# A change to a kernel

A Trainium2 kernel in raw Bass. Each change is traced through the code before it is run; then its result is given, and at the end why.

## The inputs

From the reference program:

~~~python
D_MODEL = 1024
BATCH = 1
SEQ = 512
DEPTH = 2
N_MEM = 256
A_HEADS = 8
A_HEAD_DIM = 64
A_WIDTH = A_HEADS * A_HEAD_DIM
KV_RANK = 128
IDX_HEADS = 8
IDX_DIM = 32
TOPK_MAX = 256
Q_BLOCK = 128
POOL_WINDOWS = (2, 4, 8, 16)
N_POOL_GROUPS = 4
POOL_GROUP = 64
POOL_WIDTH = N_POOL_GROUPS * POOL_GROUP
C_HEADS = 4
C_HEAD_DIM = 64
C_WIDTH = C_HEADS * C_HEAD_DIM
N_BRANCH = 3
REL_BUCKETS = 32
REL_MAX_DIST = 128
D_FF = 2816
EPS = 1e-6
NEG = -1e30
IN_SPLITS = (A_WIDTH, KV_RANK, IDX_HEADS * IDX_DIM, IDX_DIM, IDX_HEADS,
             POOL_WIDTH, C_WIDTH, N_BRANCH * D_MODEL)
IN_WIDTH = sum(IN_SPLITS)
kernel_name = "hybrid_dsa_pool_memattn_macaron"
_drawn_inputs = setup_inputs
def setup_inputs(seed: int = 0) -> dict:
    key = jax.random.key(seed)
    ks = jax.random.split(key, 24)
    f32 = jnp.float32
    L = DEPTH
    def nrm(k, shape, fan_in):
        return jax.random.normal(k, shape, f32) * fan_in ** -0.5
    def gain(k, shape):
        return 1.0 + 0.05 * jax.random.normal(k, shape, f32)
    return {
        "x": jax.random.normal(ks[0], (BATCH, SEQ, D_MODEL), f32),
        "mem": jax.random.normal(ks[1], (BATCH, N_MEM, D_MODEL), f32),
        "rel_bias": 0.5 * jax.random.normal(ks[2], (REL_BUCKETS, A_HEADS), f32),
        "ffn1_norm": gain(ks[3], (L, D_MODEL)),
        "ffn1_w_in": nrm(ks[4], (L, D_MODEL, 2 * D_FF), D_MODEL),
        "ffn1_w_out": nrm(ks[5], (L, D_FF, D_MODEL), D_FF),
        "mix_norm": gain(ks[6], (L, D_MODEL)),
        "w_in": nrm(ks[7], (L, D_MODEL, IN_WIDTH), D_MODEL),
        "kv_norm": gain(ks[8], (L, KV_RANK)),
        "w_uk": nrm(ks[9], (L, KV_RANK, A_HEADS, A_HEAD_DIM), KV_RANK),
        "w_uv": nrm(ks[10], (L, KV_RANK, A_HEADS, A_HEAD_DIM), KV_RANK),
        "w_pool": nrm(ks[11], (L, N_POOL_GROUPS, POOL_GROUP, POOL_GROUP), POOL_GROUP),
        "pool_scale": gain(ks[12], (L, POOL_WIDTH)),
        "mem_norm": gain(ks[13], (L, D_MODEL)),
        "w_mem_kv": nrm(ks[14], (L, D_MODEL, 2 * C_WIDTH), D_MODEL),
        "w_branch_a": nrm(ks[15], (L, A_WIDTH, D_MODEL), A_WIDTH),
        "w_branch_b": nrm(ks[16], (L, POOL_WIDTH, D_MODEL), POOL_WIDTH),
        "w_branch_c": nrm(ks[17], (L, C_WIDTH, D_MODEL), C_WIDTH),
        "w_out": nrm(ks[18], (L, D_MODEL, D_MODEL), D_MODEL),
        "ffn2_norm": gain(ks[19], (L, D_MODEL)),
        "ffn2_w_in": nrm(ks[20], (L, D_MODEL, 2 * D_FF), D_MODEL),
        "ffn2_w_out": nrm(ks[21], (L, D_FF, D_MODEL), D_FF),
        "final_norm": gain(ks[22], (D_MODEL,)),
    }
def setup_inputs(seed=0):
    import zlib
    import numpy as np
    out = dict(_drawn_inputs(seed))
    spreads = {}
    factors = {'kv_norm': 4.947, 'mem_norm': 8.0}
    for name, (base, spread) in spreads.items():
        noise = np.random.default_rng([zlib.crc32(name.encode()), seed]).standard_normal(out[name].shape)
        drawn = base * np.exp(spread * noise) if base else spread * noise
        out[name] = __import__('jax').numpy.asarray(drawn.astype(out[name].dtype))
    for name, factor in factors.items():
        out[name] = (out[name] * factor).astype(out[name].dtype)
    return out
~~~

## The kernel

This version passes the check below. Parts that the changes do not touch are left out, as marked.

~~~python
import math
from contextlib import ExitStack
import numpy as np
import concourse.bass as bass
from concourse import mybir
F32 = mybir.dt.float32
F32R = mybir.dt.float32r
ALU = mybir.AluOpType
ACT = mybir.ActivationFunctionType
AX = mybir.AxisListType
P = 128
D = 1024
T = 512
L = 2
M = 256
KD = D // P
QB = T // P
H = 8
HD = 64
R = 128
IH = 8
ID = 32
CH = 4
TOPK = 128
FF = 2816
FC = FF // P
BUCKETS = 32
# ... lines 28 to 33 left out
RAW_SLOTS, SPLIT_SLOTS, BANKS = 4, 2, 4
HALF = (12, 10)
# ... lines 36 to 38 left out
U_IN, C_IN = U_MEM + 4, C_MEM + 4
N_IN = 20
U_GBC, C_GBC = U_IN + N_IN, C_IN + N_IN
U_BA, C_BA = U_GBC + 3 * KD, C_GBC + 4 * KD
U_WO, C_WO = U_BA + KD, C_BA + KD
U_FFN2, C_FFN2 = U_WO + KD, C_WO + KD
UNITS, CHUNKS = U_FFN2 + U_FFN, C_FFN2 + C_FFN
assert UNITS % RAW_SLOTS == 0 and CHUNKS % BANKS == 0
G_MIX, G_FFN2, G_NEXT, G_MEM, G_KV, G_POOL = 0, 8, 16, 24, 32, 33
W_POOL, W_UK, W_UV, N_PAR = 35, 163, 675, 1187
K_ID, K_ONE, K_CAUSAL, K_COUNT, K_GAIN, N_CONST = 0, 128, 256, 384, 416, 424
N_SCORES = 3 * IH
NBIAS = 384
LINE = 128
# ... lines 53 to 55 left out
    for qb in range(QB):
# ... lines 57 to 77 left out
    kind, i = slot
# ... lines 79 to 93 left out
        kind, i = s
# ... lines 95 to 112 left out
            beside.append((tile, "score", scored, 0))
# ... lines 114 to 121 left out
        for _, kind, n, _ in PLAN[slot]:
# ... lines 123 to 131 left out
S_USES = s_uses()
S_INDEX = {u: n for n, u in enumerate(S_USES)}
# ... lines 134 to 139 left out
def head(n):
    return 2 * (n % 4) + n // 4
# ... lines 142 to 159 left out
def trunk(nc, xT, memT, wA, wB0, wB1, wM, wR, par, const, hot, rel, out, bias_rows):
    ctx = ExitStack()
    with ctx:
        def sb(name, shape, dt=F32, scope=ctx):
            return scope.enter_context(nc.sbuf_tensor(name, shape, dt))
        def sem(name):
            return ctx.enter_context(nc.semaphore(name))
        h = sb("h", [P, KD, T])
        u1H, u1L = sb("u1H", [P, KD, T], F32R), sb("u1L", [P, KD, T], F32R)
# ... lines 169 to 171 left out
        near_bias = sb("near_bias", [P, H, 2 * P])
        far_bias = sb("far_bias", [P, LINE // 4])
        cst = sb("cst", [P, N_CONST])
        pr = sb("pr", [P, N_PAR])
# ... lines 176 to 182 stand in the diff
        iw = sb("iw", [P, QB, IH])
        norm = sb("norm", [P, 3, QB])
# ... lines 185 to 188 left out
        with ExitStack() as ffn:
            u0H, u0L = sb("u0H", [P, KD, T], F32R, ffn), sb("u0L", [P, KD, T], F32R, ffn)
            hidH = sb("hidH", [P, HALF[0], T], F32R, ffn)
            hidL = sb("hidL", [P, HALF[0], T], F32R, ffn)
            mem = sb("mem", [P, KD, M], F32, ffn)
        with ExitStack() as mix:
            yH, yL = sb("yH", [P, KD, T], F32R, mix), sb("yL", [P, KD, T], F32R, mix)
            gate_a = sb("gate_a", [P, KD, T], F32, mix)
# ... lines 197 to 206 left out
            relu = sb("relu", [P, 2, T], F32, mix)
            picks = [None] + [sb(f"picks{b}", [P, P * (b + 1)], F32, mix) for b in range(1, QB)]
# ... lines 209 to 217 left out
        with ExitStack() as late:
            sb("hole0", [P, 2, KD, T], F32, late)
            sb("hole1", [P, KD, T], F32, late)
            part = sb("part", [P, KD, T], F32, late)
            gate_bc = sb("gate_bc", [P, 2, T], F32, late)
# ... lines 223 to 232 left out
        ident = cst[:, K_ID:K_ID + P]
        ones = cst[:, K_ONE:K_ONE + P]
        causal = cst[:, K_CAUSAL:K_CAUSAL + P]
        bias_scratch = near_bias[:, :, :].rearrange("p a t -> p (a t)")
        hot_sb = bias_scratch[0:BUCKETS, 0:NBIAS]
        rel_sb = bias_scratch[0:BUCKETS, NBIAS:NBIAS + H]
        bias_table = bias_scratch[0:H, 4 * P:4 * P + NBIAS]
        def masks(qb):
            return causal if qb == 0 else picks[qb][:, :]
        def gain(at, k):
            return pr[:, bass.ds(at + k, 1)]
        bank = [ctx.enter_context(nc.psum_tensor(f"bank{i}", [P, 512], F32)) for i in range(BANKS)]
        sbank = [ctx.enter_context(nc.psum_tensor(f"sbank{i}", [P, 512], F32)) for i in range(2)]
        tbank = ctx.enter_context(nc.psum_tensor("tbank", [P, 512], F32))
# ... lines 247 to 254 left out
        split_done = sem("split_done")
# ... lines 256 to 264 stand in the diff
        ssq_added = sem("ssq_added")
# ... lines 266 to 272 left out
        bias_copied = sem("bias_copied")
# ... lines 274 to 276 left out
        mem_squared = sem("mem_squared")
        mem_ssq = sem("mem_ssq")
# ... lines 279 to 293 left out
        relu_ready = sem("relu_ready")
        score_added = sem("score_added")
# ... lines 296 to 298 left out
        logits_read = sem("logits_read")
# ... lines 300 to 312 left out
        gate_exp = sem("gate_exp")
# ... lines 314 to 320 stand in the diff
        scalar_step = sem("scalar_step")
        def unit_at(l, u):
            return l * UNITS + (u + 1 + SPLIT_SLOTS)
        def chunk_at(l, c):
            return l * CHUNKS + (c + 1 + BANKS)
        def apart(eng, *waits):
            waits = [(s, eng.to_reg(value)) for s, value in waits]
            eng.wait_ge(const_loaded, 16)
            for s, value in waits:
                eng.wait_ge(s, value)
        class Steps:
            def __init__(self, eng, s):
                self.eng, self.s, self.n = eng, s, 0
            def done(self, ins):
                self.n += 1
                ins.then_inc(self.s, 1)
            def wait(self):
                self.eng.wait_ge(self.s, self.n)
# ... lines 339 to 421 left out
        def _(pe):
# ... lines 423 to 440 left out
            def sum_rows(src, n, cols=T):
                pe.wait_ge(norm_taken, n)
                for b in range(cols // P):
                    mm = pe.matmul(obank[:, b:b + 1], src[:, b * P:(b + 1) * P], ones[:, 0:1], start=True, stop=True)
                mm.then_inc(norm_sum, 1)
            def spread(diag, n, cols=T):
                pe.wait_ge(norm_diag, n)
# ... lines 448 to 457 stand in the diff
                            take_unit(n)
                            free_bank(m)
                            ready = None
                            if first and i == 0:
                                def ready(k):
                                    pe.wait_ge(u_ready, l * 24 + (u_from + k + 1))
                            within = {3: lambda: spread(tb, l * 5 + norm_n)} if first and i == 2 else None
                            exact(bank[i][:, :], i % 2, [(k, k) for k in range(KD)], u0H, u0L,
                                  before=ready, within=within).then_inc(unit_used, 1)
# ... lines 467 to 473 stand in the diff
                                free_bank(l * CHUNKS + j * 4 + (c + i))
                                for part_ in range(2):
                                    take_unit(l * UNITS + j * 8 + (u + 2 * i + part_))
                                    tiles = [(t, t + half * part_) for t in range(half)]
# ... lines 478 to 490 stand in the diff
                    with pe.Fori(0, HALF[1] // 2) as j:
# ... lines 492 to 499 stand in the diff
                        free_bank(l * CHUNKS + (C_MEM + i))
# ... lines 501 to 521 left out
                    if i == 0:
                        pe.wait_ge(ssq_added, l * 24 + 16)
                        sum_rows(ssq[:, :], l * 5 + 3)
                    if i == 1:
                        spread(tb, l * 5 + 3)
                def s_bank_free(use):
                    n = S_INDEX[use]
                    if n < 2:
# ... lines 530 to 536 stand in the diff
                                   "Q": lambda: (qlat_ready, l * 8 + (2 * at - 1 + part_)),
                                   "U": lambda: (ya_ready, l * 4 + at),
                                   "B": lambda: (yb_ready, l * 2 + at)}[step]()
                def score(s):
                    qb, hd = 1 + s // IH, s % IH
                    width = P * (qb + 1)
# ... lines 543 to 702 left out
                for f in range(KD):
# ... lines 704 to 707 left out
                    exact(bank[(C_BA + f) % BANKS][:, :], (U_BA + f) % 2, [(k, k) for k in range(4)],
                          yH, yL).then_inc(unit_used, 1)
                for f in range(KD):
                    take_unit(l * UNITS + (U_WO + f))
                    free_bank(l * CHUNKS + (C_WO + f))
# ... lines 713 to 722 stand in the diff
        @block.scalar
        def _(act):
            own = Steps(act, scalar_step)
            def root(n, blocks=QB):
                act.wait_ge(norm_var, n)
                act.activation(norm[:, 1, 0:blocks], norm[:, 0, 0:blocks], ACT.Sqrt).then_inc(norm_root, 1)
# ... lines 729 to 732 left out
            for k in range(KD):
                if k % 2 == 0:
# ... lines 735 to 746 stand in the diff
                                                     ap=[bias_table.ap[0], [0, P], [1, NBIAS]])
                                  ).then_inc(bias_stored, 16)
            act.dma_start(far_bias[:, 0:H], bass.AP(tensor=rel.tensor, offset=(BUCKETS - 1) * H,
# ... lines 750 to 765 stand in the diff
                                                                  ap=[[NBIAS - 1, P], [P * NBIAS, H], [1, 2 * P]])
# ... lines 767 to 792 stand in the diff
                    if kind == "N":
                        return
                    n = S_INDEX[("step", i, 0)]
                    src = sbank[n % 2]
                    if kind == "A":
                        m = SOFTMAX.index(i)
                        width = P * (a + 1)
# ... lines 800 to 823 left out
                    elif kind == "B":
                        act.wait_ge(s_full, l * len(S_USES) + (n + 1))
                        act.activation(yH[:, 4 + a, :], src[:, :], ACT.Copy,
                                       scale=pr[:, G_POOL + a:G_POOL + a + 1]).then_inc(yb_high, 1)
# ... lines 828 to 877 left out
                def score(s):
# ... lines 879 to 887 stand in the diff
                    for tile, what, n, _ in PLAN[at]:
                        if tile < AFTER:
                            (step if what == "step" else score)(n)
                    if at == ("in", 0):
                        act.wait_ge(evacuated, chunk_at(l, C_IN))
# ... lines 893 to 895 left out
                        act.activation(iwT, misc[ID:ID + IH, :], ACT.Copy).then_inc(ik_ready, 1)
                    if at == ("in", 1):
                        act.wait_ge(evacuated, chunk_at(l, C_IN + 1))
                        act.activation(ckv_sq, ckv[:, :], ACT.Square).then_inc(ckv_squared, 1)
# ... lines 900 to 921 left out
                for f in range(KD):
# ... lines 923 to 937 stand in the diff
        def _(dve):
            own = Steps(dve, vector_step)
            for _b in range(BANKS):
                dve.sem_inc(evacuated, 1)
            def inverse_rms(n, diag, count, blocks=QB):
                v, s, r = (norm[:, i, 0:blocks] for i in range(3))
                dve.wait_ge(norm_sum, n)
                dve.tensor_scalar(v, obank[:, 0:blocks], 1.0 / count, EPS, ALU.mult, ALU.add).then_inc(norm_var, 1)
# ... lines 946 to 963 stand in the diff
                        ins.then_inc(norm_diag, 1)
            def take_rms(n, dst, cols=T):
                dve.wait_ge(norm_spread, n)
                own.done(dve.tensor_copy(dst, obank[:, 0:cols]))
                own.wait()
                dve.sem_inc(norm_taken, 1)
            own.done(dve.memset(ssq[:, :], 0.0))
            own.wait()
            dve.wait_ge(const_loaded, 16)
            for k in range(KD):
                if k % 2 == 0:
                    dve.wait_ge(x_loaded[k // 2], 16)
                dve.wait_ge(u_high, k + 1)
                dve.scalar_tensor_tensor(u0L[:, k, :], h[:, k, :], cst[:, K_GAIN + k:K_GAIN + k + 1],
                                         u0H[:, k, :].bitcast(F32), ALU.mult, ALU.subtract).then_inc(u_ready, 1)
# ... lines 979 to 1006 stand in the diff
                    own.restart()
                    with dve.Fori(0, HALF[0] // 2) as j:
                        hidden(j, unit, chunk, hid_from)
                    if unit == 0:
                        own.done(dve.memset(ssq[:, 0:M], 0.0))
                        own.wait()
                        for k in range(KD):
# ... lines 1014 to 1020 stand in the diff
                            row = h[:, bass.ds(j * 4 + i, 1), :].rearrange("p a t -> p (a t)")
                            dve.scalar_tensor_tensor(row, bank[i][:, :], 0.5, row, ALU.mult, ALU.add
                                                     ).then_inc(evacuated, 1)
                    if unit == 0:
                        inverse_rms(l * 5 + 2, ssq, D, M // P)
                        own.restart()
                    with dve.Fori(0, HALF[1] // 2) as j:
                        hidden(j, unit + 40, chunk + 32, hid_from + HALF[0])
                    if unit == 0:
# ... lines 1030 to 1052 stand in the diff
                dve.wait_ge(unit_used, unit_at(l, 59))
                for k in range(KD):
                    ins = dve.tensor_tensor(mem[:, k, :], mem[:, k, :], mem_rms[:, :], ALU.mult)
                    if k < KD - 1:
                        own.done(ins)
                    else:
                        ins.then_inc(mem_normed, 1)
                dve.wait_ge(par_loaded, l * 16 + 16)
                for k in range(KD):
                    dve.wait_ge(mem_high, l * KD + (k + 1))
# ... lines 1063 to 1069 stand in the diff
                    dve.tensor_copy(dst, bank[i][:, 0:M]).then_inc(evacuated, 1)
                dve.wait_ge(bias_loaded, l * 16 + 16)
                dve.wait_ge(far_loaded, 16)
                mem_kv(0)
                inverse_rms(l * 5 + 3, tb, D)
# ... lines 1075 to 1079 left out
                def pick_round():
                    qb, n = 1 + rounds_done[0] // (TOPK // 8), rounds_done[0] % (TOPK // 8)
# ... lines 1082 to 1085 left out
                    own.wait()
                    if n == TOPK // 8 - 1:
                        own.done(dve.tensor_scalar(picks[qb][:, :], picks[qb][:, :], PICKED, NEG,
                                                   ALU.not_equal, ALU.mult))
                        own.wait()
# ... lines 1091 to 1094 left out
                def add_score(s):
                    qb, hd = 1 + s // IH, s % IH
# ... lines 1097 to 1114 stand in the diff
                        own.done(dve.tensor_copy(dst[:, :, 0:by], src[:, :, 0:by]))
                        own.wait()
                    if piece == 0:
                        dve.wait_ge(evacuated, chunk_at(l, C_IN + 11))
# ... lines 1119 to 1136 left out
                def logits(i):
# ... lines 1138 to 1141 left out
                    src = sbank[n % 2]
                    if kind == "A":
# ... lines 1144 to 1147 left out
                        width, near = P * (a + 1), P * max(a - 1, 0)
                        p, mask = probs[:, m % 3, :], masks(a)
                        read = l * 32 + (KIND_INDEX[i] + 1)
# ... lines 1151 to 1168 stand in the diff
                        m = SOFTMAX.index(i)
                        dve.wait_ge(s_full, l * len(S_USES) + (n + 1))
                        dve.tensor_reduce(nmax[:, m % 4, :], src[:, :].rearrange("p (a t) -> p a t", a=2), AX.X,
# ... lines 1172 to 1209 left out
                for at in SLOTS:
# ... lines 1211 to 1216 left out
                    if kind == "in":
                        off = i if i < N_IN else N_IN + 3 * ((i - N_IN) // 2) + (i - N_IN) % 2
                        cof = i if i < N_IN else N_IN + 4 * ((i - N_IN) // 2) + (i - N_IN) % 2
                        src = bank[(C_IN + cof) % BANKS][:, :]
# ... lines 1221 to 1224 left out
                        elif 4 <= i < 6:
                            dve.scalar_tensor_tensor(qc[:, i - 4, :], src, HD ** -0.5, rms[:, :], ALU.mult,
                                                     ALU.mult).then_inc(evacuated, 1)
                        else:
# ... lines 1229 to 1231 left out
                            dve.tensor_tensor(dst, src, rms[:, :], ALU.mult).then_inc(evacuated, 1)
                    else:
                        dve.wait_ge(unit_used, unit_at(l, U_GBC + 3 * i + 2))
                        c = C_GBC + 4 * i + 2
# ... lines 1236 to 1243 stand in the diff
                                          ALU.subtract).then_inc(ik_low, 1)
                        dve.wait_ge(iw_full, l + 1)
                        dve.tensor_scalar(iw[:, :, :].rearrange("p a b -> p (a b)"), tbank[:, 0:QB * IH],
                                          IH ** -0.5, None, ALU.mult).then_inc(iw_ready, 1)
                        dve.wait_ge(iw_ready, l + 1)
                        inverse_rms(l * 5 + 4, tb, R)
                    if at in (("in", 2), ("in", 3)):
                        c = i - 2
                        dve.wait_ge(iq_high, l * 2 + (c + 1))
                        for j in range(4):
                            rows = slice(ID * j, ID * j + ID)
                            dve.tensor_tensor(iq_stack[ID:2 * ID, 4 * c + j, :], iq[rows, c, P:T],
                                              iqH[rows, c, :].bitcast(F32), ALU.subtract).then_inc(iq_low, 1)
                    if at == ("in", 3):
                        take_rms(l * 5 + 4, ckv_rms)
                        dve.scalar_tensor_tensor(ckv[:, :], ckv[:, :], pr[:, G_KV:G_KV + 1], ckv_rms,
                                                 ALU.mult, ALU.mult).then_inc(ckv_ready, 1)
# ... lines 1261 to 1297 stand in the diff
                dve.scalar_tensor_tensor(gate_a[:, k, :], h[:, k, :], gain(G_NEXT, k), rms[:, :],
                                         ALU.mult, ALU.mult).then_inc(out_ready, 1)
# ... lines 1300 to 1328 left out
        after = a["ffn1_norm"][l + 1] if l + 1 < L else a["final_norm"]
# ... lines 1330 to 1352 left out
~~~

## The check

Each version is built for the chip and then run in the instruction-level simulator with its race detector on. The run must end, and the outputs must be finite and agree with the reference within bounds. A version can fail by a data race, a semaphore race, a deadlock, NaN or inf, wrong values, a read of memory that it has not written, or a refusal by the build. The simulator fills memory that was never written with NaN and refuses most reads of bytes that still belong to an earlier tile.

## Change 1, to the kernel above

~~~diff
--- before.py
+++ after.py
@@ -176,7 +176,6 @@
         rms = sb("rms", [P, T])
         mem_rms = sb("mem_rms", [P, M])
         ssq = sb("ssq", [P, T])
-        sq = sb("sq", [P, T])
         ta = sb("ta", [P, T])
         tb = sb("tb", [P, T])
         sg = sb("sg", [P, 2, T])
@@ -256,9 +255,10 @@
         unit_used = sem("unit_used")
         evacuated = sem("evacuated")
         sigmoid_ready = sem("sigmoid_ready")
+        scaled = sem("scaled")
         gated = sem("gated")
         hidden_high = sem("hidden_high")
-        hidden_ready = sem("hidden_ready")
+        h_added = sem("h_added")
         u_high = sem("u_high")
         squared = sem("squared")
         u_ready = sem("u_ready")
@@ -314,7 +314,6 @@
         gate_ready = sem("gate_ready")
         merged_sum = sem("merged_sum")
         merged_high = sem("merged_high")
-        merged_ready = sem("merged_ready")
         out_ready = sem("out_ready")
         out_stored = [sem(f"out_stored{s}") for s in range(4)]
         vector_step = sem("vector_step")
@@ -448,10 +447,10 @@
                 pe.matmul(obank[:, 0:cols], ones, diag[:, 0:cols], start=True, stop=True).then_inc(norm_spread, 1)
             pe.wait_ge(const_loaded, 16)
             pe.wait_ge(rel_loaded, 32)
-            pe.matmul(sbank[0][0:H, 0:NBIAS], rel_sb, hot_sb, start=True, stop=True
+            pe.matmul(tbank[0:H, 0:NBIAS], rel_sb, hot_sb, start=True, stop=True
                       ).then_inc(bias_full, 1)
             with pe.Fori(0, L) as l:
-                def ffn(unit, chunk, u_from, hid_from, ssq_count, norm_n):
+                def ffn(unit, chunk, u_from, ssq_count, norm_n):
                     def hidden(j, u, c, first):
                         for i in range(4):
                             n, m = l * UNITS + j * 4 + (u + i), l * CHUNKS + j * 4 + (c + i)
@@ -467,7 +466,7 @@
                             if first and i == 0:
                                 pe.wait_ge(ssq_added, l * 24 + ssq_count)
                                 sum_rows(ssq[:, :], l * 5 + norm_n)
-                    def outs(u, c, n_hid, hid):
+                    def outs(u, c, n_hid, hid_chunk):
                         half = n_hid // 2
                         with pe.Fori(0, 2) as j:
                             for i in range(4):
@@ -478,13 +477,13 @@
                                     ready = None
                                     if i == 0:
                                         def ready(k):
-                                            pe.wait_ge(hidden_ready, l * 44 + (hid + k + 1))
+                                            pe.wait_ge(evacuated, chunk_at(l, hid_chunk + 2 * k + 1))
                                     exact(bank[i][:, :], part_, tiles, hidH, hidL, first=part_ == 0,
                                           last=part_ == 1, before=ready).then_inc(unit_used, 1)
                     hidden(0, unit, chunk, True)
                     with pe.Fori(1, HALF[0] // 2) as j:
                         hidden(j, unit, chunk, False)
-                    outs(unit + 24, chunk + 24, HALF[0], hid_from)
+                    outs(unit + 24, chunk + 24, HALF[0], chunk)
                     if unit == 0:
                         pe.wait_ge(mem_ssq, l * KD + KD)
                         sum_rows(ssq[:, 0:M], l * 5 + 2, M)
@@ -492,8 +491,8 @@
                         hidden(j, unit + 40, chunk + 32, False)
                     if unit == 0:
                         spread(ssq, l * 5 + 2, M)
-                    outs(unit + 60, chunk + 52, HALF[1], hid_from + HALF[0])
-                ffn(0, 0, 0, 0, 8, 1)
+                    outs(unit + 60, chunk + 52, HALF[1], chunk + 32)
+                ffn(0, 0, 0, 8, 1)
                 for i in range(4):
                     take_unit(l * UNITS + (U_MEM + i))
                     if i < 3:
@@ -530,7 +529,7 @@
                         return n % 2, ()
                     kind, i, part_ = S_USES[n - 2]
                     if kind == "score":
-                        return n % 2, (relu_ready, l * N_SCORES + (i + 1))
+                        return n % 2, (score_added, l * N_SCORES + (i + 1))
                     step, at = STEPS[i][0], KIND_INDEX[i] + 1
                     return n % 2, {"A": lambda: (logits_read, l * 32 + at),
                                    "C": lambda: (exp_done, l * N_SOFT + (SOFTMAX.index(i) + 1)),
@@ -713,10 +712,10 @@
                     ready = None
                     if f == 0:
                         def ready(k):
-                            pe.wait_ge(merged_ready, l * KD + (k + 1))
+                            pe.wait_ge(evacuated, chunk_at(l, C_BA + k))
                     exact(bank[(C_WO + f) % BANKS][:, :], (U_WO + f) % 2, [(k, k) for k in range(KD)],
                           u1H, u1L, before=ready).then_inc(unit_used, 1)
-                ffn(U_FFN2, C_FFN2, 16, sum(HALF), 24, 5)
+                ffn(U_FFN2, C_FFN2, 16, 24, 5)
             pe.wait_ge(ssq_added, L * 24 + 8)
             sum_rows(ssq[:, :], L * 5 + 1)
             spread(tb, L * 5 + 1)
@@ -735,12 +734,12 @@
                     act.wait_ge(x_loaded[k // 2], 16)
                 act.activation(u0H[:, k, :], h[:, k, :], ACT.Copy,
                                scale=cst[:, K_GAIN + k:K_GAIN + k + 1]).then_inc(u_high, 1)
-                if k:
-                    act.wait_ge(ssq_added, k)
-                act.activation(sq[:, :], h[:, k, :], ACT.Square).then_inc(squared, 1)
+                if k >= 2:
+                    act.wait_ge(ssq_added, k - 1)
+                act.activation(sbank[k % 2][:, :], h[:, k, :], ACT.Square).then_inc(squared, 1)
                 if k == 2:
                     act.wait_ge(bias_full, 1)
-                    act.activation(bias_table, sbank[0][0:H, 0:NBIAS], ACT.Copy).then_inc(bias_copied, 1)
+                    act.activation(bias_table, tbank[0:H, 0:NBIAS], ACT.Copy).then_inc(bias_copied, 1)
                 if k == 3:
                     act.wait_ge(bias_copied, 1)
                     act.dma_start(bias_rows, bass.AP(tensor=bias_table.tensor, offset=bias_table.offset,
@@ -750,16 +749,16 @@
                                                     ap=[[0, P], [1, H]])).then_inc(far_loaded, 16)
             with act.Fori(0, L) as l:
                 def ffn(chunk, hid_from, root_n, hi, g, n_from):
-                    def hidden(j, c, hid):
+                    def hidden(j, hid):
                         for i in range(2):
-                            act.wait_ge(evacuated, chunk_at(l, c + 2 * i) + j * 4)
-                            act.activation(sg[:, 0, :], ta[:, :], ACT.Sigmoid).then_inc(sigmoid_ready, 1)
+                            act.wait_ge(scaled, l * 44 + j * 2 + (hid + i + 1))
+                            act.activation(sg[:, 0, :], bank[2 * i][:, :], ACT.Sigmoid).then_inc(sigmoid_ready, 1)
                             apart(act, (gated, l * 44 + j * 2 + (hid + i + 1)))
                             act.activation(hidH[:, bass.ds(j * 2 + i, 1), :].rearrange("p a t -> p (a t)"),
-                                           sg[:, 1, :], ACT.Copy).then_inc(hidden_high, 1)
+                                           bank[2 * i + 1][:, :], ACT.Copy).then_inc(hidden_high, 1)
                     root(l * 5 + root_n)
                     with act.Fori(0, HALF[0] // 2) as j:
-                        hidden(j, chunk, hid_from)
+                        hidden(j, hid_from)
                     if chunk == 0:
                         act.wait_ge(bias_stored, 16)
                         act.dma_start(near_bias[:, :, :], bass.AP(tensor=bias_rows.tensor, offset=P - 1,
@@ -767,26 +766,27 @@
                                       ).then_inc(bias_loaded, 16)
                         act.wait_ge(mem_loaded, l * 16 + 16)
                         for k in range(KD):
-                            if k:
-                                act.wait_ge(mem_ssq, l * KD + k)
-                            act.activation(sq[:, 0:M], mem[:, k, :], ACT.Square).then_inc(mem_squared, 1)
+                            if k >= 2:
+                                act.wait_ge(mem_ssq, l * KD + (k - 1))
+                            act.activation(sbank[k % 2][:, 0:M], mem[:, k, :], ACT.Square).then_inc(mem_squared, 1)
                         root(l * 5 + 2, M // P)
                     with act.Fori(0, HALF[1] // 2) as j:
-                        hidden(j, chunk + 32, hid_from + HALF[0])
-                def last_half(chunk, n_from, g, hi):
-                    with act.Fori(0, KD) as k:
-                        apart(act, (evacuated, chunk_at(l, chunk + 52) + k))
-                        kk = bass.ds(k, 1)
-                        row = lambda t: t[:, kk, :].rearrange("p a t -> p (a t)")
-                        act.activation(row(hi), row(h), ACT.Copy, scale=gain(g, k)).then_inc(u_high, 1)
-                        apart(act, (ssq_added, l * 24 + k + n_from))
-                        act.activation(sq[:, :], row(h), ACT.Square).then_inc(squared, 1)
+                        hidden(j, hid_from + HALF[0])
+                def last_half(n_from, g, hi):
+                    with act.Fori(0, 2) as j:
+                        for i in range(4):
+                            n = l * 24 + j * 4 + (n_from + i + 1)
+                            apart(act, (h_added, n - KD))
+                            act.activation(hi[:, bass.ds(j * 4 + i, 1), :].rearrange("p a t -> p (a t)"),
+                                           bank[i][:, :], ACT.Copy, scale=gain(g, j * 4 + i)).then_inc(u_high, 1)
+                            apart(act, (ssq_added, n - 2))
+                            act.activation(sbank[i % 2][:, :], bank[i][:, :], ACT.Square).then_inc(squared, 1)
                 ffn(0, 0, 1, u1H, G_MIX, 8)
                 act.wait_ge(mem_normed, l + 1)
                 for k in range(KD):
                     act.activation(mem_hi[:, k, :], mem[:, k, :], ACT.Copy,
                                    scale=pr[:, G_MEM + k:G_MEM + k + 1]).then_inc(mem_high, 1)
-                last_half(0, 8, G_MIX, u1H)
+                last_half(8, G_MIX, u1H)
                 root(l * 5 + 3)
                 def exps(i):
                     kind, a, b = STEPS[i]
@@ -879,9 +879,7 @@
                     width = P * (2 + s // IH)
                     n = S_INDEX[("score", s, 0)]
                     act.wait_ge(s_full, l * len(S_USES) + (n + 1))
-                    if s >= 2:
-                        act.wait_ge(score_added, l * N_SCORES + (s - 1))
-                    act.activation(relu[:, s % 2, 0:width], sbank[n % 2][:, 0:width], ACT.Relu,
+                    act.activation(sbank[n % 2][:, 0:width], sbank[n % 2][:, 0:width], ACT.Relu,
                                    scale=ID ** -0.5).then_inc(relu_ready, 1)
                 for at in SLOTS:
                     kind, i = at
@@ -923,15 +921,16 @@
                     act.activation(gate_a[:, f, :], gate_a[:, f, :], ACT.Sigmoid).then_inc(gate_ready, 1)
                 for f in range(KD):
                     act.wait_ge(merged_sum, l * KD + (f + 1))
-                    act.activation(u1H[:, f, :], (tb, sg)[0][:, :], ACT.Copy).then_inc(merged_high, 1)
+                    act.activation(u1H[:, f, :], bank[(C_BA + f) % BANKS][:, :], ACT.Copy).then_inc(merged_high, 1)
                 for k in range(KD):
-                    act.wait_ge(evacuated, chunk_at(l, C_WO + k))
-                    act.activation(u0H[:, k, :], h[:, k, :], ACT.Copy,
+                    src = bank[(C_WO + k) % BANKS][:, :]
+                    act.wait_ge(h_added, l * 24 + (8 + k + 1))
+                    act.activation(u0H[:, k, :], src, ACT.Copy,
                                    scale=pr[:, G_FFN2 + k:G_FFN2 + k + 1]).then_inc(u_high, 1)
-                    act.wait_ge(ssq_added, l * 24 + (16 + k))
-                    act.activation(sq[:, :], h[:, k, :], ACT.Square).then_inc(squared, 1)
+                    act.wait_ge(ssq_added, l * 24 + (16 + k - 1))
+                    act.activation(sbank[k % 2][:, :], src, ACT.Square).then_inc(squared, 1)
                 ffn(C_FFN2, sum(HALF), 5, u0H, G_NEXT, 24)
-                last_half(C_FFN2, 24, G_NEXT, u0H)
+                last_half(24, G_NEXT, u0H)
                 own.restart()
             root(L * 5 + 1)
         @block.vector
@@ -946,18 +945,17 @@
                 dve.wait_ge(norm_root, n)
                 own.done(dve.reciprocal(r, s))
                 own.wait()
-                own.done(dve.tensor_tensor(s, r, r, ALU.mult))
-                own.wait()
-                own.done(dve.tensor_tensor(s, s, v, ALU.mult))
+                for b in range(blocks):
+                    own.done(dve.tensor_scalar(s[:, b:b + 1], r[:, b:b + 1], r[:, b:b + 1], v[:, b:b + 1],
+                                               ALU.mult, ALU.mult))
                 own.wait()
                 own.done(dve.tensor_scalar(s, s, -0.5, 1.5, ALU.mult, ALU.add))
-                own.wait()
-                own.done(dve.tensor_tensor(r, r, s, ALU.mult))
                 own.wait()
                 for b in range(blocks):
                     if b == blocks - 1:
                         own.wait()
-                    ins = dve.tensor_scalar(diag[:, b * P:(b + 1) * P], ident, r[:, b:b + 1], None, ALU.mult)
+                    ins = dve.tensor_scalar(diag[:, b * P:(b + 1) * P], ident, r[:, b:b + 1], s[:, b:b + 1],
+                                            ALU.mult, ALU.mult)
                     if b < blocks - 1:
                         own.done(ins)
                     else:
@@ -979,28 +977,28 @@
                 dve.wait_ge(squared, k + 1)
                 if k:
                     dve.wait_ge(ssq_added, k)
-                dve.tensor_tensor(ssq[:, :], ssq[:, :], sq[:, :], ALU.add).then_inc(ssq_added, 1)
+                dve.tensor_tensor(ssq[:, :], sbank[k % 2][:, :], ssq[:, :], ALU.add).then_inc(ssq_added, 1)
             own.restart()
             with dve.Fori(0, L) as l:
                 def ffn(unit, chunk, hid_from, norm_n):
                     def hidden(j, u, c, hid):
                         for i in range(2):
                             n = l * 44 + j * 2 + (hid + i + 1)
+                            a, b = bank[2 * i][:, :], bank[2 * i + 1][:, :]
                             dve.wait_ge(unit_used, unit_at(l, u + 2 * i) + j * 4)
-                            dve.tensor_tensor(ta[:, :], bank[2 * i][:, :], rms[:, :], ALU.mult).then_inc(evacuated, 1)
+                            dve.tensor_tensor(a, a, rms[:, :], ALU.mult).then_inc(scaled, 1)
                             dve.wait_ge(unit_used, unit_at(l, u + 2 * i + 1) + j * 4)
-                            dve.tensor_tensor(tb[:, :], bank[2 * i + 1][:, :], rms[:, :], ALU.mult
-                                              ).then_inc(evacuated, 1)
-                            dve.wait_ge(evacuated, chunk_at(l, c + 2 * i + 1) + j * 4)
+                            own.done(dve.tensor_tensor(b, b, rms[:, :], ALU.mult))
                             dve.wait_ge(sigmoid_ready, n)
-                            own.done(dve.tensor_tensor(ta[:, :], ta[:, :], sg[:, 0, :], ALU.mult))
+                            dve.tensor_tensor(ta[:, :], a, sg[:, 0, :], ALU.mult).then_inc(evacuated, 1)
                             own.wait()
-                            dve.tensor_tensor(sg[:, 1, :], ta[:, :], tb[:, :], ALU.mult).then_inc(gated, 1)
+                            dve.wait_ge(evacuated, chunk_at(l, c + 2 * i) + j * 4)
+                            dve.tensor_tensor(b, b, ta[:, :], ALU.mult).then_inc(gated, 1)
                             dve.wait_ge(hidden_high, n)
                             kk = bass.ds(j * 2 + i, 1)
-                            dve.tensor_tensor(hidL[:, kk, :].rearrange("p a t -> p (a t)"), sg[:, 1, :],
+                            dve.tensor_tensor(hidL[:, kk, :].rearrange("p a t -> p (a t)"), b,
                                               hidH[:, kk, :].rearrange("p a t -> p (a t)").bitcast(F32),
-                                              ALU.subtract).then_inc(hidden_ready, 1)
+                                              ALU.subtract).then_inc(evacuated, 1)
                         own.restart()
                     inverse_rms(l * 5 + norm_n, tb, D)
                     take_rms(l * 5 + norm_n, rms[:, :])
@@ -1014,7 +1012,8 @@
                             dve.wait_ge(mem_squared, l * KD + (k + 1))
                             if k:
                                 dve.wait_ge(mem_ssq, l * KD + k)
-                            dve.tensor_tensor(ssq[:, 0:M], ssq[:, 0:M], sq[:, 0:M], ALU.add).then_inc(mem_ssq, 1)
+                            dve.tensor_tensor(ssq[:, 0:M], sbank[k % 2][:, 0:M], ssq[:, 0:M], ALU.add
+                                              ).then_inc(mem_ssq, 1)
                     with dve.Fori(0, 2) as j:
                         for i in range(4):
                             dve.wait_ge(unit_used, unit_at(l, unit + 24 + 2 * i + 1) + j * 8)
@@ -1030,23 +1029,24 @@
                         take_rms(l * 5 + 2, mem_rms[:, :], M)
                     dve.wait_ge(evacuated, chunk_at(l, chunk + 51))
                     own.done(dve.memset(ssq[:, :], 0.0))
-                def finish_h(k, ps, c, scale, n, g, hi, lo):
+                def finish_h(k, ps, sq, scale, n, g, hi, lo):
                     row = (lambda t: t[:, k, :]) if isinstance(k, int) else (
                         lambda t: t[:, bass.ds(k, 1), :].rearrange("p a t -> p (a t)"))
-                    dve.scalar_tensor_tensor(row(h), ps, scale, row(h), ALU.mult, ALU.add).then_inc(evacuated, 1)
-                    dve.wait_ge(evacuated, c)
+                    dve.scalar_tensor_tensor(ps, ps, scale, row(h), ALU.mult, ALU.add).then_inc(h_added, 1)
+                    dve.wait_ge(h_added, n - KD)
                     dve.wait_ge(u_high, n)
-                    dve.scalar_tensor_tensor(row(lo), row(h), gain(g, k), row(hi).bitcast(F32),
+                    dve.scalar_tensor_tensor(row(lo), ps, gain(g, k), row(hi).bitcast(F32),
                                              ALU.mult, ALU.subtract).then_inc(u_ready, 1)
-                    dve.wait_ge(squared, n)
+                    apart(dve, (squared, n))
+                    dve.tensor_copy(row(h), ps).then_inc(evacuated, 1)
                     dve.wait_ge(ssq_added, n - 1)
-                    dve.tensor_tensor(ssq[:, :], ssq[:, :], sq[:, :], ALU.add).then_inc(ssq_added, 1)
-                def last_half(unit, chunk, n_from, g, hi, lo):
+                    dve.tensor_tensor(ssq[:, :], sq, ssq[:, :], ALU.add).then_inc(ssq_added, 1)
+                def last_half(unit, n_from, g, hi, lo):
                     own.restart()
                     with dve.Fori(0, 2) as j:
                         for i in range(4):
                             dve.wait_ge(unit_used, unit_at(l, unit + 60 + 2 * i + 1) + j * 8)
-                            finish_h(j * 4 + i, bank[i][:, :], chunk_at(l, chunk + 52 + i) + j * 4, 0.5,
+                            finish_h(j * 4 + i, bank[i][:, :], sbank[i % 2][:, :], 0.5,
                                      l * 24 + j * 4 + (n_from + i + 1), g, hi, lo)
                 ffn(0, 0, 0, 1)
                 dve.wait_ge(mem_loaded, l * 16 + 16)
@@ -1063,7 +1063,7 @@
                     dve.scalar_tensor_tensor(mem_lo[:, k, :], mem[:, k, :], pr[:, G_MEM + k:G_MEM + k + 1],
                                              mem_hi[:, k, :].bitcast(F32), ALU.mult, ALU.subtract
                                              ).then_inc(mem_ready, 1)
-                last_half(0, 0, 8, G_MIX, u1H, u1L)
+                last_half(0, 8, G_MIX, u1H, u1L)
                 def mem_kv(i):
                     dve.wait_ge(unit_used, unit_at(l, U_MEM + (i if i < 2 else 3)))
                     dst = kc[:, i, :] if i < 2 else vc[:, i - 2, :]
@@ -1097,18 +1097,18 @@
                     width = P * (qb + 1)
                     dve.wait_ge(relu_ready, l * N_SCORES + (s + 1))
                     w = iw[:, qb, hd:hd + 1]
+                    src = sbank[S_INDEX[("score", s, 0)] % 2]
                     if hd == 0:
-                        dve.tensor_scalar(picks[qb][:, :], relu[:, s % 2, 0:width], w, None, ALU.mult
-                                          ).then_inc(score_added, 1)
+                        own.done(dve.tensor_scalar(picks[qb][:, 0:qb * P], src[:, 0:qb * P], w, None, ALU.mult))
+                        dve.scalar_tensor_tensor(picks[qb][:, qb * P:width], src[:, qb * P:width], w, causal,
+                                                 ALU.mult, ALU.add).then_inc(score_added, 1)
+                        own.wait()
                     else:
                         dve.wait_ge(score_added, l * N_SCORES + s)
-                        dve.scalar_tensor_tensor(picks[qb][:, :], relu[:, s % 2, 0:width], w, picks[qb][:, :],
+                        dve.scalar_tensor_tensor(picks[qb][:, :], src[:, 0:width], w, picks[qb][:, :],
                                                  ALU.mult, ALU.add).then_inc(score_added, 1)
                     if hd == IH - 1:
                         dve.wait_ge(score_added, l * N_SCORES + (s + 1))
-                        last = picks[qb][:, qb * P:(qb + 1) * P]
-                        own.done(dve.tensor_tensor(last, last, causal, ALU.add))
-                        own.wait()
                 def window_means(piece):
                     def widen(dst, src, by):
                         own.done(dve.tensor_tensor(dst[:, :, by:T], src[:, :, by:T], src[:, :, 0:T - by], ALU.add))
@@ -1151,18 +1151,16 @@
                         dve.wait_ge(s_full, l * len(S_USES) + (n + 1))
                         if m >= 3:
                             dve.wait_ge(t_full, l * N_SOFT + (m - 2))
-                        ins = dve.tensor_tensor(p[:, near:width], src[:, near:width],
-                                                near_bias[:, head(b), 2 * P - (width - near):2 * P], ALU.add)
+                        own.done(dve.tensor_tensor(src[:, near:width], src[:, near:width],
+                                                   near_bias[:, head(b), 2 * P - (width - near):2 * P], ALU.add))
                         if near:
-                            own.done(ins)
-                            dve.scalar_tensor_tensor(p[:, 0:near], src[:, 0:near], far_bias[:, head(b):head(b) + 1],
-                                                     mask[:, 0:near], ALU.add, ALU.add).then_inc(logits_read, 1)
-                            own.wait()
-                        else:
-                            ins.then_inc(logits_read, 1)
+                            own.done(dve.scalar_tensor_tensor(p[:, 0:near], src[:, 0:near],
+                                                              far_bias[:, head(b):head(b) + 1], mask[:, 0:near],
+                                                              ALU.add, ALU.add))
+                        own.wait()
+                        dve.tensor_tensor(p[:, near:width], src[:, near:width], mask[:, near:width], ALU.add
+                                          ).then_inc(logits_read, 1)
                         dve.wait_ge(logits_read, read)
-                        own.done(dve.tensor_tensor(p[:, near:width], p[:, near:width], mask[:, near:width], ALU.add))
-                        own.wait()
                         dve.tensor_reduce(nmax[:, m % 4, 0:1], p[:, 0:width], AX.X, ALU.max, negate=True
                                           ).then_inc(logit_max, 1)
                     elif kind == "C":
@@ -1236,8 +1234,11 @@
                         dve.wait_ge(gate_exp, l * 16 + (2 * i + 2))
                         dve.tensor_tensor(ta[:, :], bank[c % BANKS][:, :], gate_bc[:, 0, :], ALU.mult
                                           ).then_inc(evacuated, 1)
-                        dve.tensor_tensor(tb[:, :], bank[(c + 1) % BANKS][:, :], gate_bc[:, 1, :], ALU.mult
-                                          ).then_inc(evacuated, 1)
+                        last = bank[(c + 1) % BANKS][:, :]
+                        own.done(dve.tensor_tensor(last, last, gate_bc[:, 1, :], ALU.mult))
+                        own.wait()
+                        dve.wait_ge(evacuated, chunk_at(l, c))
+                        dve.tensor_tensor(part[:, i, :], last, ta[:, :], ALU.add).then_inc(evacuated, 1)
                     if at == ("in", 2):
                         dve.wait_ge(ik_ready, l * 3 + 3)
                         dve.tensor_tensor(ik_stack[2 * ID:3 * ID, :], misc[0:ID, :], ik_stack[0:ID, :].bitcast(F32),
@@ -1261,37 +1262,32 @@
                     for tile, _, n, n_picks in PLAN[at]:
                         if tile == AFTER:
                             step(n, n_picks)
-                    if kind == "bc":
-                        dve.wait_ge(evacuated, chunk_at(l, c + 1))
-                        own.done(dve.tensor_tensor(part[:, i, :], ta[:, :], tb[:, :], ALU.add))
-                        own.wait()
                     if at in MEANS_AT:
                         window_means(MEANS_AT[at])
                 def merged_low(f):
                     dve.wait_ge(merged_high, l * KD + (f + 1))
-                    dve.tensor_tensor(u1L[:, f, :], tb[:, :], u1H[:, f, :].bitcast(F32), ALU.subtract
-                                      ).then_inc(merged_ready, 1)
+                    dve.tensor_tensor(u1L[:, f, :], bank[(C_BA + f) % BANKS][:, :], u1H[:, f, :].bitcast(F32),
+                                      ALU.subtract).then_inc(evacuated, 1)
                 for f in range(KD):
+                    merged = bank[(C_BA + f) % BANKS][:, :]
                     dve.wait_ge(unit_used, unit_at(l, U_BA + f))
-                    if f:
-                        dve.wait_ge(merged_sum, l * KD + f)
                     dve.wait_ge(gate_ready, l * KD + (f + 1))
-                    dve.tensor_tensor(ta[:, :], bank[(C_BA + f) % BANKS][:, :], gate_a[:, f, :], ALU.mult
-                                      ).then_inc(evacuated, 1)
+                    own.done(dve.tensor_tensor(merged, merged, gate_a[:, f, :], ALU.mult))
                     if f:
                         merged_low(f - 1)
-                        dve.wait_ge(merged_ready, l * KD + f)
-                    dve.wait_ge(evacuated, chunk_at(l, C_BA + f))
-                    dve.tensor_tensor(tb[:, :], ta[:, :], part[:, f, :], ALU.add).then_inc(merged_sum, 1)
+                    own.wait()
+                    if f == 0:
+                        dve.wait_ge(evacuated, chunk_at(l, C_BA - 1))
+                    dve.tensor_tensor(merged, merged, part[:, f, :], ALU.add).then_inc(merged_sum, 1)
                 merged_low(KD - 1)
                 own.done(dve.memset(ssq[:, :], 0.0))
                 own.restart()
                 for k in range(KD):
                     dve.wait_ge(unit_used, unit_at(l, U_WO + k))
-                    finish_h(k, bank[(C_WO + k) % BANKS][:, :], chunk_at(l, C_WO + k), 1.0,
+                    finish_h(k, bank[(C_WO + k) % BANKS][:, :], sbank[k % 2][:, :], 1.0,
                              l * 24 + (16 + k + 1), G_FFN2, u0H, u0L)
                 ffn(U_FFN2, C_FFN2, sum(HALF), 5)
-                last_half(U_FFN2, C_FFN2, 24, G_NEXT, u0H, u0L)
+                last_half(U_FFN2, 24, G_NEXT, u0H, u0L)
             inverse_rms(L * 5 + 1, tb, D)
             take_rms(L * 5 + 1, rms[:, :])
             for k in range(KD):
~~~

### Trace

1. The hunks.
   - `sq` is dropped. Semaphores `scaled` and `h_added` replace `hidden_ready` and `merged_ready`.
   - The bias matmul moves from `sbank[0]` to `tbank`.
   - PE: `outs` waits on `evacuated` instead of `hidden_ready`, a reused score bank waits on `score_added`, and the output product waits on `evacuated` instead of `merged_ready`.
   - ACT: squares go to `sbank[k % 2]`. Sigmoid, hidden high half, `last_half`, merged high half and WO read PSUM `bank`. Relu is in place in `sbank`.
   - DVE: `inverse_rms` is reshaped. `hidden`, `finish_h`, logits, gated branches and the merge work in place in PSUM. The causal mask is added at head 0.

2. Bias and first squares. `tbank` is [P, 512], and [0:8, 0:384] fits. ACT reads it after `bias_full`. Square k writes `sbank[k % 2]` after `ssq_added >= k - 1`, so k=2 waits for add 0, which read the same bank, and k=7 waits for 6, which is add 5. DVE reads after `squared >= k + 1`. The two engines stay on different banks.

3. `inverse_rms`. `s[:, b] = r*r*v`, then `1.5 - 0.5 s`, then `ident * r * s`: the same Newton step. An `own.wait()` stands after the reciprocal, after the loop, and after the affine. Both pointer scalars are fp32 in SBUF. ACT's next `root` overwrites `norm[:, 1]` only after a later `norm_var`, which follows `norm_diag`, the spread and `norm_taken`. Closed.

4. `hidden`, i=0, j=0. `a *= rms` increments `scaled` to 1; ACT's sigmoid reads bank 0 while DVE scales bank 1. After `sigmoid_ready`, `ta = a*sg` gives `evacuated` for chunk c. `own.wait()` covers b, and `wait_ge(evacuated, chunk_at(l, c + 2 * i) + j * 4)` covers `ta`. Then `b *= ta` gives `gated`, ACT copies bank 1, and DVE reads it after `hidden_high`. The low half increments `evacuated` for chunk c+1. There are two increments per i, four per j, as before. PE refills bank 0 after the first and bank 1 after the second, when no reader is left. Each DVE op has one PSUM input, within the Trainium skill's PSUM limit for VectorE.

5. `outs` readiness. k=0 waits for chunk+1, k=5 for chunk+11, k=11 for chunk+23: the low half of hidden chunk k each time. The second half ends at chunk+32+19 = chunk+51, its last hidden chunk. Hidden evacuation does not wait on `outs` of the same half, so no cycle appears.

6. Memory squares. Square k=2 waits `mem_ssq >= l*8+1`, add 0. Earlier squares in `sbank` were consumed before `root(l*5+1)` could pass, since PE waited for all `ssq_added`. Closed.

7. `finish_h` numbers. l=0, `n_from`=8, first n=9: `h_added` must be 1, the first increment. The last ffn1 row is n=16 and `h_added` 8. WO k=0 has n=17 and ACT waits for `l*24+9`, matching n-8. ffn2 begins at n=25 and 17. The next layer begins at 33 and 25, as 24 per layer requires. The square waits for n-2, the previous use of that `sbank`.

8. `finish_h` on one bank. DVE writes `ps`; ACT copies it, incrementing `u_high`; ACT then runs `Square` on the same `bank[i]`, held only by `ssq_added >= n - 2`. DVE, released by `u_high`, reads `ps` for the low half. Are these two reads ordered? No printed line orders them. Both are reads, so the bytes are not in doubt. `evacuated` is raised by `tensor_copy(row(h), ps)` after `apart(dve, (squared, n))`, so PE cannot overwrite early. The Trainium skill's PSUM page states that ScalarE and VectorE reads of one bank and quadrant at once do collide on silicon. Whether the simulator reports an overlap of two reads is not shown. This stays open as the main risk.

9. Rows of `h`. The last four copies increment `evacuated`, and no printed line waits for them by that name. After each copy DVE issues the `ssq` add, and PE waits for `ssq_added` before the final `norm_sum`, which DVE awaits before reading `h`. The passing code relies on the same later-increment form: seven `mem` multiplies precede the one that increments `mem_normed`, with ACT reading all rows. The VectorE queue is strict FIFO by the skill's pages. Closed on that footing.

10. Scores. Relu in place keeps `sbank` live until DVE's add, and `s_bank_free` now waits on `score_added` i+1, so PE cannot overwrite it. At head 0 the first slice is written by `own.done` and the last 128 columns by the op adding `causal`; `own.wait()` and the next `wait_ge(score_added, ...)` cover both. Head 7 waits for its own add. Masked columns hold about -1e30 through all heads. Could PE wait for an add that DVE reaches only later? The plan builder is left out; the "A" uses already make PE wait on DVE reads in the same plan, so no cycle is visible.

11. Logits. For a=3, near=256, width=512: `src[256:512] += near_bias`, `p[0:256]` from `src`, `own.wait()`, then `p[256:512]` with the mask raises `logits_read`. Both `src` reads precede the release. For a=0, near=0 and the middle op is skipped. Sums are the same as before.

12. Gated branches. Chunk c is released after `ta`, and c+1 after `part = last + ta`. The next `ta` write follows `unit_used` for the next i, whose chunk c+5 needed c+1 evacuated, so the read of `ta` is over.

13. Merge. f=0 waits for chunk `C_BA - 1`, which is `C_GBC + 31`, the last `part`. f=1 multiplies its bank, runs `merged_low(0)` on another bank after `merged_high`, then adds `part`. `merged_low(7)` closes the loop. Increments remain one per chunk, and WO's `ready(k)` names chunk `C_BA + k`. ACT's copy and the low half on one bank are ordered by `merged_high`.

14. Weighing. Counts, values and space hold (`sq` is gone, nothing grows). The riskiest new access is the low half in `finish_h` beside ACT's `Square` on one bank. It involves two reads, and the write and refill around it are closed by `h_added` and by `apart(dve, (squared, n))` before `evacuated`. A pass is the likelier forecast, with a bank-conflict report as the main alternative.

Verdict before the run: it passes the check (chance of passing: 66 in 100).

### Result

The version failed with a data race.

~~~text
PsumBankConflict: PSUM bank conflict (core 0): DVE READ(bank0) and the earlier Activation READ(bank0) both use PSUM bank 0, partitions 0-31, and nothing orders them: the earlier instruction is Activation instruction #88 and engine DVE is only synchronized with Activation instructions through #87.
Prior Instruction I-6162 : ACT Activation wait:S[ssq_added]>=R[Activation_tmp_6158] out=[dt.float32@sbank0_set:[[512, 128], [1, 512]]] in=[dt.float32@bank0_set:[[512, 128], [1, 512]], 0, 1, 0] func=ActivationFunctionType.Square  update:S[squared]++1
Current Instruction I-7739 : DVE TensorScalarPtr out=[dt.float32r@u1L_set:R[DVE_tmp_7737][[4096, 128], [1, 512]]] in=[dt.float32@bank0_set:[[512, 128], [1, 512]], dt.float32@pr_set:R[DVE_tmp_7742][[1187, 128], [1, 1]], dt.float32@u1H_set:R[DVE_tmp_7744][[4096, 128], [1, 512]]] op0=AluOpType.mult reverse0=False op1=AluOpType.subtract reverse1=False apply_transpose=False is_tensor_scalar_addr=False is_scalar_tensor_tensor=True is_tensor_tensor_scan=False negate_second_output=False  update:S[u_ready]++1
~~~

## Trying a fix

Step 8 left this open: Activation's `Square` on `bank0` is instruction #88, while `u_high` synchronizes DVE only through #87. The low half must wait for `squared` first; `finish_h` serves both `last_half` calls and WO, so moving its existing `apart` mends all three.

~~~diff
--- before.py
+++ after.py
@@ -1036,7 +1036,7 @@
                     dve.wait_ge(h_added, n - KD)
                     dve.wait_ge(u_high, n)
+                    apart(dve, (squared, n))
                     dve.scalar_tensor_tensor(row(lo), ps, gain(g, k), row(hi).bitcast(F32),
                                              ALU.mult, ALU.subtract).then_inc(u_ready, 1)
-                    apart(dve, (squared, n))
                     dve.tensor_copy(row(h), ps).then_inc(evacuated, 1)
                     dve.wait_ge(ssq_added, n - 1)
~~~

The low half and the copy, both DVE reads of `ps`, now follow ACT's `Square`. That square needs only `ssq_added` at `n - 2`, raised in an earlier call, so the moved wait closes no cycle, and no count or space changes. The remaining risk is a later fault that the conflict hid, mainly the score banks, where PE now waits for DVE's adds and the plan is not printed. A pass remains the likelier outcome. Chance of passing: 74 in 100.

The patched version passed the check.

The pass confirms the fault that the try named and its cure: the low half now follows the `Square`. It proves nothing on a chip, where the patched version was not run. Only the overlap of those two reads is given up.

The forecast's "needs only `ssq_added`" is false: a wait for `h_added` also precedes the `Square` in ACT's queue, in `last_half` and in WO. The same `finish_h` call raises that count before the moved wait, so still no cycle closes. At n=9 and n=10 the opening rows, no earlier `finish_h` call, raised the bound.

## Why change 1 failed

The deciding rule, in the message and on the Trainium skill's PSUM page, is that two engines may not use one bank and quadrant unordered, reads included.

Before the change the Copy, the `Square` and the low half all took their data from `h` in SBUF, so the rule did not reach them.

A chip would be harmed where the reads overlap: that page measures ScalarE-read with VectorE-read raising `PSUM_COLLISION` and returning wrong data.

The trace in hindsight. Step 8 found the pair but played it down: "Both are reads, so the bytes are not in doubt." That contradicts the page it cites, which says colliding readers mostly get wrong data. It left open whether the simulator reports two reads, although the check runs a race detector and the page counts reads against reads as a collision. Numbers already at hand settled that nothing orders the pair: at l=0, n=9 the bound of the `Square` is 7, met before the loop, and `squared` was awaited only after the low half.

Step 14 then ranked a pass above an unordered pair and rested on the write and refill being closed by `h_added` and `apart(dve, (squared, n))`, which is true, but neither wait lay between the two reads.

Step 7 is false where it calls n-2 "the previous use of that `sbank`" for every square. At n=9 the memory squares, and at n=17 the score steps, used the bank after add n-2. ACT's wait for `mem_normed` covers the first case; some lines of the second are left out, and the patched version passed with both unchanged.

To carry over. When a change moves operands from SBUF into PSUM, pair every access by two engines to the same bank and quadrant, two reads included, and find the semaphore between each pair; a wait on the first of two ACT reads does not cover the second.
